# A change to a kernel

A Trainium2 kernel in raw Bass. Each change is traced through the code before it is run; then its result is given, and at the end why.

## The inputs

From the reference program:

~~~python
D_MODEL = 2048
BATCH = 1
SEQ = 256
DEPTH = 2
CHUNK = 64
N_MIXERS = 2
N_FOX = (DEPTH + 1) // 2
N_RWKV = DEPTH // 2
FOX_HEADS = 16
FOX_HEAD_DIM = D_MODEL // FOX_HEADS
Q_BLOCK = 128
RWKV_HEAD_DIM = 64
RWKV_HEADS = D_MODEL // RWKV_HEAD_DIM
DECAY_LORA = 96
AAA_LORA = 96
GATE_LORA = 256
D_FF = 5632
CONV_WIDTH = 3
NORM_EPS = 1e-6
GN_EPS = 64e-5
kernel_name = "hybrid_fox_rwkv7_convffn_adaln"
_drawn_inputs = setup_inputs
def setup_inputs(seed: int = 0) -> dict:
    key = jax.random.key(seed)
    ks = jax.random.split(key, 32)
    D, F, H, N = D_MODEL, D_FF, FOX_HEADS, RWKV_HEAD_DIM
    nrm = lambda k, shape, s: jax.random.normal(k, shape, jnp.float32) * s
    return {
        "x": nrm(ks[0], (BATCH, SEQ, D), 1.0),
        "c": nrm(ks[1], (BATCH, D), 1.0),
        "mod_w": nrm(ks[2], (DEPTH, D, 6 * D), 0.5 * D ** -0.5),
        "mod_b": nrm(ks[3], (DEPTH, 6 * D), 0.01),
        "norm_g": 1.0 + nrm(ks[4], (DEPTH, 4, D), 0.05),
        "fox_w_in": nrm(ks[5], (N_FOX, D, 3 * D + H), D ** -0.5),
        "fox_b_f": jax.random.uniform(ks[6], (N_FOX, H), jnp.float32, 1.0, 5.0),
        "fox_w_out": nrm(ks[7], (N_FOX, D, D), D ** -0.5),
        "rwkv_mu": jax.random.uniform(ks[8], (N_RWKV, 6, D), jnp.float32),
        "rwkv_w0": jax.random.uniform(ks[9], (N_RWKV, D), jnp.float32, -6.0, -1.0),
        "rwkv_w1": nrm(ks[10], (N_RWKV, D, DECAY_LORA), D ** -0.5),
        "rwkv_w2": nrm(ks[11], (N_RWKV, DECAY_LORA, D), 0.1 * DECAY_LORA ** -0.5),
        "rwkv_a0": nrm(ks[12], (N_RWKV, D), 0.1),
        "rwkv_a1": nrm(ks[13], (N_RWKV, D, AAA_LORA), D ** -0.5),
        "rwkv_a2": nrm(ks[14], (N_RWKV, AAA_LORA, D), 0.1 * AAA_LORA ** -0.5),
        "rwkv_g1": nrm(ks[15], (N_RWKV, D, GATE_LORA), D ** -0.5),
        "rwkv_g2": nrm(ks[16], (N_RWKV, GATE_LORA, D), GATE_LORA ** -0.5),
        "rwkv_k_k": 0.85 + nrm(ks[17], (N_RWKV, D), 0.05),
        "rwkv_k_a": 1.0 + nrm(ks[18], (N_RWKV, D), 0.05),
        "rwkv_r_k": nrm(ks[19], (N_RWKV, RWKV_HEADS, N), 0.1),
        "rwkv_w_r": nrm(ks[20], (N_RWKV, D, D), D ** -0.5),
        "rwkv_w_k": nrm(ks[21], (N_RWKV, D, D), D ** -0.5),
        "rwkv_w_v": nrm(ks[22], (N_RWKV, D, D), D ** -0.5),
        "rwkv_w_o": nrm(ks[23], (N_RWKV, D, D), D ** -0.5),
        "rwkv_gn_w": 1.0 + nrm(ks[24], (N_RWKV, D), 0.05),
        "rwkv_gn_b": nrm(ks[25], (N_RWKV, D), 0.01),
        "ffn_w_in": nrm(ks[26], (DEPTH, D, 2 * F), D ** -0.5),
        "ffn_conv_w": nrm(ks[27], (DEPTH, CONV_WIDTH, 2 * F), CONV_WIDTH ** -0.5),
        "ffn_conv_b": nrm(ks[28], (DEPTH, 2 * F), 0.01),
        "ffn_w_out": nrm(ks[29], (DEPTH, F, D), F ** -0.5),
    }
def setup_inputs(seed=0):
    import zlib
    import numpy as np
    out = dict(_drawn_inputs(seed))
    spreads = {}
    factors = {'rwkv_w1': 8.0,
     'rwkv_w2': 8.0,
     'rwkv_a0': 4.289,
     'rwkv_a1': 4.235,
     'rwkv_a2': 4.248,
     'rwkv_gn_w': 4.083,
     'rwkv_gn_b': 8.0,
     'ffn_conv_b': 8.0}
    for name, (base, spread) in spreads.items():
        noise = np.random.default_rng([zlib.crc32(name.encode()), seed]).standard_normal(out[name].shape)
        drawn = base * np.exp(spread * noise) if base else spread * noise
        out[name] = __import__('jax').numpy.asarray(drawn.astype(out[name].dtype))
    for name, factor in factors.items():
        out[name] = (out[name] * factor).astype(out[name].dtype)
    return out
~~~

## The kernel

This version passes the check below. Parts that the changes do not touch are left out, as marked.

~~~python
import math
from contextlib import ExitStack
import numpy as np
import concourse.bass as bass
from concourse import mybir
F32 = mybir.dt.float32
F32R = mybir.dt.float32r
I32 = mybir.dt.int32
ALU = mybir.AluOpType
ACT = mybir.ActivationFunctionType
AX_X = mybir.AxisListType.X
ds = bass.ds
P = 128
D = 2048
S = 256
FF = 5632
KT = D // P
FT = FF // P
TT = S // P
SLAB = 256
# ... lines 21 to 24 left out
CH = S // HD
NR, NH = 4, 4
PIECE_KT = 4
# ... lines 28 to 31 left out
UP_GROUP, UP_GROUPS = 3, 4
# ... lines 33 to 37 left out
C_CONVB = C_CONVW + 6 * 2 * FT
# ... lines 39 to 69 left out
class Phase:
    raw_count = weight_count = unit_count = 0
    ring_count = [0, 0]
# ... lines 73 to 79 stand in the diff
        self.ring0, self.held = list(Phase.ring_count), dict(Phase.holder)
        self.nw, self.units = pattern.count("W"), (len(pattern) - pattern.count("W")) // KT
        self.w_at = [k for k, c in enumerate(pattern) if c == "W"]
        self.m_at = [k for k, c in enumerate(pattern) if c != "W"]
        self.rings = [[k for k, c in enumerate(pattern) if (c == "M") == bool(ring)] for ring in range(2)]
# ... lines 85 to 102 left out
    def done(self, i, k):
        return i * len(self.pattern) + (self.raw0 + k + 1)
# ... lines 105 to 111 left out
    def half(self, w):
        return (self.w0 + w) % NH
    def weight(self, i, w):
        return i * self.nw + (self.w0 + w + 1)
# ... lines 116 to 118 left out
    def __init__(self, sem, names, first=""):
        self.sem, self.names, self.first, self.next = sem, names.split(), first.split(), 0
        assert len(set(self.names + self.first)) == len(self.names + self.first), names
    def inc(self, name):
        n = self.next - len(self.first)
        due = self.first[self.next] if n < 0 else self.names[n % len(self.names)]
        assert due == name, (due, name)
        self.next += 1
        return self.sem, 1
    def at(self, name, i=0):
        if name in self.first:
            return self.sem, self.first.index(name) + 1
        return self.sem, i * len(self.names) + (len(self.first) + self.names.index(name) + 1)
# ... lines 132 to 134 left out
def at_start(i, n):
    return isinstance(i, int) and i == 0 and n <= 0
def spread(w, m, kind="m"):
    out, given = "", 0
    for n in range(w):
        out += "W"
        while given < m * (n + 1) // w:
            out, given = out + kind, given + 1
    return out
def trunk(nc, a, out):
    Phase.raw_count = Phase.weight_count = Phase.unit_count = 0
    Phase.ring_count, Phase.holder = [0, 0], {}
    ph_mod = Phase(4, "Mm" * (KT // 2))
    ph_fox = Phase(8, "WW" + spread(10, KT, "M"), early=2)
# ... lines 149 to 155 stand in the diff
    ph_rkv = [None] + [Phase(4, "W" * 8) for _ in range(2)]
    ph_chunk = Phase(8, "m" * (KT // 2), gemv=1)
# ... lines 158 to 163 stand in the diff
    ctx = ExitStack()
    with ctx:
# ... lines 166 to 169 left out
        O_X = base
        O_XS = O_X + 4 * KT * S
        O_RAW = O_XS + 8 * KT * S
        O_HI = O_RAW + NR * 4096
        O_LO = O_HI + NH * 4096
        O_ACT = O_LO + NH * 4096
        O_SMALL = O_ACT + 8 * FT * S
        def at(name, offset, shape, dt=F32):
            n = 4
            for s in shape[1:]:
                n *= s
            return nc.alloc_sbuf_tensor_at(name, shape, dt, offset=offset), offset + n
# ... lines 182 to 186 left out
        x, _ = at("x", O_X, [P, KT, S])
        xs, _ = at("xs", O_XS, [P, KT, 2, S], F32R)
        y, _ = at("y", O_XS, [P, KT, S])
        sq, _ = at("sq", O_XS + 4 * KT * S, [P, KT, S])
        raw, _ = at("raw", O_RAW, [P, NR, 1024])
        whi, _ = at("whi", O_HI, [P, NH, 4, SLAB], F32R)
        wlo, _ = at("wlo", O_LO, [P, NH, 4, SLAB], F32R)
        act, _ = at("act", O_ACT, [P, FT, 2, S], F32R)
# ... lines 195 to 205 left out
        gain_in = take(small, "gain_in", [P, KT])
        gain_out = take(small, "gain_out", [P, KT])
        rs = take(small, "rs", [P, S])
# ... lines 209 to 218 left out
        tb4, _ = at("tb4", o_macc, [P, 4, S])
# ... lines 220 to 250 left out
        rk, _ = at("rk", O_ACT, [P, KT, 2, S])
        O_V = O_ACT + 8 * KT * S
        O_HB = O_V + 8 * KT * S
        vfm, _ = at("vfm", O_V, [P, KT, S])
        r = [O_HB, O_SMALL]
        hb = take(r, "hb", [P, KT, S + 1])
# ... lines 257 to 259 left out
        ta = take(r, "ta", [LORA, S])
        tg = take(r, "tg", [P, 2, S])
# ... lines 262 to 267 stand in the diff
        U = [P, 2, S]
        sig = take(r1, "sig", [P, 2, 2, S])
# ... lines 270 to 301 left out
        nrb, _ = at("nrb", o_mfin_up, [P, 8, HD])
# ... lines 303 to 308 left out
        ps = [duo[b // 2][:, b % 2, :] for b in range(4)]
# ... lines 310 to 315 left out
        raw_done = sem("raw_done")
        w_hi = sem("w_hi")
        w_used = sem("w_used")
# ... lines 319 to 325 left out
        def steps(name, names, first=""):
# ... lines 327 to 331 left out
        norm = [dict(v=steps(f"norm{n}_v", "rinv gain " + (
# ... lines 333 to 348 left out
                   s1=steps(f"up{n}_s1", "side"), s2=steps(f"up{n}_s2", "side"),
                   u1=steps(f"up{n}_u1", "u"), u2=steps(f"up{n}_u2", "u"),
                   v1=steps(f"up{n}_v1", "p0 p1 c0 c1"), v2=steps(f"up{n}_v2", "p0 p1 c0 c1 prod lo"),
                   z=steps(f"up{n}_z", "zero")) for n in range(2)]
        lo_a = steps("lo_a", "tw ta tg")
        mix_zero = steps("mix_zero", "zero")
        mix_now, mix_sum, mix_hi, mix_lo = (steps(f"mix_{n}", n) for n in ("now", "sum", "hi", "lo"))
# ... lines 356 to 377 left out
        w_rkv = [feat(a[n][0]) for n in ("rwkv_w_r", "rwkv_w_k", "rwkv_w_v")]
        w_o = feat(a["rwkv_w_o"][0])
        w_up = [feat(a["ffn_w_in"][n]) for n in range(2)]
# ... lines 381 to 400 left out
        R_AT = (0, 10, 20, 32)
# ... lines 402 to 406 left out
        def scaled_tile(t):
            return (vb if t // 4 % 2 else tb4)[:, t % 4, :]
        def shift_col(n, t):
            k = MODT * (n // 2) + 3 * KT * (n % 2) + t
            return mod[:, k:k + 1]
        def sums(ph):
            return (sqsum, mfin_up) if ph is ph_up[0] else (macc, mfin)
        def up_weight(n, i, w):
            return i * 8 + (ph_up[n].w0 + w + 1)
# ... lines 416 to 444 left out
        def _(sp):
            def piece(ph, i, k, src, n=None):
                slot = ph.raw(k)
                free = ph.freed(i, k)
                if not isinstance(free, int) or free > 0:
                    sp.wait_ge(raw_done, free)
                dst = slots[slot] if n is None else slots[slot][:, 0:n]
                if len(src.shape) == 3 and src.shape[1] > 1:
                    dst = dst.rearrange("p (k n) -> p k n", k=src.shape[1])
                elif len(src.shape) == 3:
                    dst = dst.rearrange("p (k n) -> p k n", k=1)
                sp.dma_start(dst, src).then_inc(raw_in[slot], 16)
            def stream(ph, i, wsrc, layer=0, tile0=0):
                w = m = 0
                cols = unit_cols.get(ph, 0)
                for k, c in enumerate(ph.pattern):
                    if c == "W":
                        piece(ph, i, k, wsrc(w))
                        w += 1
                    else:
                        u, kt = divmod(m, KT)
                        at_col = i * (cols * ph.units) + (tile0 * P + u * cols)
                        piece(ph, i, k, mod_w[layer][:, kt:kt + 1, ds(at_col, cols)], cols)
                        m += 1
# ... lines 469 to 485 left out
            def out_pieces(ph, wt, per_slab, layer=0, tile0=0):
                def one(i):
                    stream(ph, i, lambda w: wt[:, 4 * (w % per_slab):4 * (w % per_slab) + 4,
                                               ds(i * (4 * SLAB) + (w // per_slab) * SLAB, SLAB)], layer, tile0)
                laps(ph.iters, one)
# ... lines 491 to 499 stand in the diff
                    return
                some(ph_up[0], 0, UP_GROUP)
                some(ph_up_rest, UP_GROUPS * UP_GROUP, 1)
            out_pieces(ph_fox_out, fox_w_out, 4, 0, 80)
            up_pieces(0)
# ... lines 505 to 512 stand in the diff
                elif i == 2:
                    for k in range(4):
                        piece(ph_r, 0, LORA_AT[2][0] + k, g1[:, 4 * k:4 * k + 4, :])
            for j in (1, 2):
                with sp.Fori(0, 4) as i:
                    stream(ph_rkv[j], i, lambda w: w_rkv[j][:, 4 * (w % 4):4 * (w % 4) + 4,
                                                            ds(i * (2 * SLAB) + (w // 4) * SLAB, SLAB)])
            sp.wait_ge(*norm[2]["a"].at("hi7"))
            sp.dma_start(lvl[:, :, :], a["consts"][:, K_LEVEL:K_LEVEL + LEVELS * P].rearrange(
                "p (l s) -> p l s", l=LEVELS)).then_inc(lvl_in, 16)
            def lora_second(i):
                sp.dma_start(lw[0:LORA, 0, :], a["rwkv_w2"][0][:, ds(i * SLAB, SLAB)]).then_inc(lw_in, 16)
                sp.dma_start(lw[0:LORA, 1, :], a["rwkv_a2"][0][:, ds(i * SLAB, SLAB)]).then_inc(lw_in, 16)
                sp.dma_start(lw[:, 2:4, :], a["rwkv_g2"][0].rearrange("(k p) n -> p k n", p=P)[
                    :, :, ds(i * SLAB, SLAB)]).then_inc(lw_in, 16)
# ... lines 528 to 534 left out
            sp.wait_ge(w_used, ph_rkv[2].weight(3, 7))
# ... lines 536 to 556 left out
        def _(pool):
            def sum_squares(n):
                o = outp[n]
                for s in range(NSLAB - 1):
                    pool.wait_ge(*o["a"].at("sq", s))
                    src = sq[:, 2 * s:2 * s + 2, :].rearrange("p t s -> p (t s)")
                    if s == 0:
                        pool.tensor_copy(sqsum[:, :], src).then_inc(*o["g"].inc("add"))
                    else:
                        pool.wait_ge(*o["g"].at("add", s - 1))
                        pool.tensor_tensor(sqsum[:, :], sqsum[:, :], src, ALU.add).then_inc(*o["g"].inc("add"))
# ... lines 568 to 617 left out
        def _(sc):
            def hi(ph, i, w):
                k = ph.w_at[w]
                slot, half = ph.raw(k), ph.half(w)
                sc.wait_ge(raw_in[slot], ph.landed(i, k))
                if not at_start(i, ph.w0 + w + 1 - NH):
                    sc.wait_ge(w_used, ph.weight(i, w - NH))
# ... lines 625 to 631 stand in the diff
                    if ph and w < ph.early:
                        hi(ph, 0, w)
# ... lines 634 to 637 left out
            def x_squares(n, x_ready):
                s = norm[n]
                for g in groups:
                    sc.wait_ge(*x_ready(g))
                    sc.activation(sq[:, 4 * g:4 * g + 4, :], x[:, 4 * g:4 * g + 4, :], ACT.Square).then_inc(
# ... lines 643 to 649 stand in the diff
                    for t in range(2 * r_, 2 * r_ + 2):
# ... lines 651 to 656 stand in the diff
                    slab = i * 4 + s
                    sc.wait_ge(w_used, ph.weight(i, (s + 1) * per_slab - 1))
                    src = ps[s][:, :].rearrange("p (m t) -> p m t", m=2)
                    for m in range(2):
                        gained = {} if n == 3 else dict(scale=gain_out[:, ds(slab * 2 + m, 1)])
                        last = sc.activation(y[:, ds(slab * 2 + m, 1), :].rearrange("p a s -> p (a s)"), src[:, m, :],
                                             ACT.Copy, **gained)
                    last.then_inc(*o["a"].inc("y"))
                    sc.activation(sq[:, ds(slab * 2, 2), :], src, ACT.Square).then_inc(*o["a"].inc("sq"))
# ... lines 666 to 677 left out
                sc.activation(rs[:, :], ps[4][:, 0:S], ACT.Sqrt, bias=eps[0], scale=1.0 / D).then_inc(
# ... lines 679 to 683 left out
            def crow_in(b, r0, n, src):
                nonlocal n_rows
                sc.dma_start(crow[r0:r0 + n, b, :], src).then_inc(rows_in, 16)
# ... lines 687 to 710 left out
            sc.activation(wfh[:, :, :], wf[:, :, :], ACT.Copy).then_inc(*fg_a.inc("hi"))
            def fox_q(i):
                sc.wait_ge(w_used, ph_fox.weight(i, 3))
                sc.activation(qf[:, :, :], ps[0][:, :].rearrange("p (m t) -> p m t", m=2), ACT.Copy,
                              scale=float(P) ** -0.5).then_inc(*fx_a.inc("q"))
            def fox_k(i):
                sc.wait_ge(w_used, ph_fox.weight(i, 7))
                sc.activation(kf[:, :, :], ps[1][:, :].rearrange("p (m t) -> p m t", m=2),
                              ACT.Copy).then_inc(*fx_a.inc("k"))
            def fox_v(i):
                sc.wait_ge(w_used, ph_fox.weight(i, 11))
# ... lines 722 to 730 left out
            def attn_hi(a_):
                sc.wait_ge(*at_pe.at("o", a_))
                for h in range(2):
                    sc.activation(act[:, ds(a_ * 2 + h, 1), 0, :].rearrange("p a s -> p (a s)"), ps[3 + h][:, 0:S],
                                  ACT.Copy).then_inc(*at_a.inc(f"hi{h}"))
            def fox_body(i, first):
                for w in range(12):
# ... lines 738 to 742 left out
                    if w == 7:
                        fox_q(i)
                        if first:
# ... lines 746 to 748 left out
                            sc.activation(gb[:, :], gb[:, :], ACT.Ln, bias=con[0:HEADS, K_ONE:K_ONE + 1]).then_inc(
# ... lines 750 to 758 left out
            early(ph_fox_out, 1, 2)
            attn_hi(7)
            early(ph_fox_out, 3)
# ... lines 762 to 769 stand in the diff
                    sc.wait_ge(*s["u2" if half else "u1"].at("u", i))
                    for m in range(2):
                        c = i * 2 + (half * FT + m)
                        sc.activation(vb[:, 2 * half + m, :], ub[:, 2 * half + m, 2:S + 2], ACT.Identity,
                                      bias=col[:, ds(c + (C_CONVB + 2 * FT * n), 1)],
# ... lines 775 to 779 left out
                def product_hi(i):
                    sc.wait_ge(*s["v2"].at("prod", i))
                    sc.activation(act[:, ds(i * 2, 2), 0, :], vb[:, 2:4, :], ACT.Copy).then_inc(*s["a2"].inc("hi"))
                def body(i, first, ph, j, w0):
                    for w in range(8):
# ... lines 785 to 789 left out
                        if w == 3 and not first:
                            side(i - 1, 1)
                        if w == 4 and not first:
                            taps(i - 1, 1, s["a2"])
                        if w == 6 and not first:
                            product_hi(i - 1)
# ... lines 796 to 802 stand in the diff
                gelu(UP_ITERS - 1)
                side(UP_ITERS - 1, 1)
                taps(UP_ITERS - 1, 1, s["a2"])
                early(ph_down[n], 1, 2)
# ... lines 807 to 817 stand in the diff
                                         ACT.Copy, scale=omu[:, ds(g * 2 + (KT * MIXES[m] + t), 1)])
                last.then_inc(*mix_now.inc("now"))
# ... lines 820 to 833 stand in the diff
                dst = vfm[:, tiles, :] if j == 2 else rk[:, tiles, j, :]
                sc.activation(dst, duo[s][:, :, S:2 * S], ACT.Copy).then_inc(*rk_a[j].inc(f"s{s}"))
            def lora_out(n):
                func, dst, src, name = (
                    (ACT.Tanh, tw[:, :], ps[4][0:LORA, 0:S], "tw"), (ACT.Copy, ta[:, :], ps[5][0:LORA, 0:S], "ta"),
                    (ACT.Sigmoid, tg[:, :, :], ps[6][:, :].rearrange("p (m t) -> p m t", m=2), "tg"))[n]
# ... lines 840 to 847 stand in the diff
                    hi_new(ph_r, 0, R_AT[i] + w)
                    if w == 1 and i:
                        side(0, i - 1, 1, ph_r.weight(0, R_AT[i - 1] + 7))
# ... lines 851 to 853 left out
                        mixed_hi(m, g, g % 4)
                    for g in MIX_NOW[w]:
# ... lines 856 to 862 stand in the diff
            side(0, 3, 1, ph_r.weight(0, R_AT[3] + 7))
            for j in (1, 2):
                def rkv_body(i, first):
                    for w in range(8):
                        hi(ph_rkv[j], i, w)
                        if w == 1 and j == 1:
                            if first:
                                sc.wait_ge(w_used, ph_r.weight(0, 39))
                            sc.wait_ge(*mix_lo.at("lo", i * 2 + (8 * 5 - 1)))
# ... lines 872 to 882 left out
            def sigmoids(i):
                t0 = i * 2
                sc.wait_ge(*hd_pe.at("lora", i))
                for b, nm in enumerate(("sw", "sa")):
                    for p in range(2):
                        sc.activation(sig[:, b, p, :], ps[4 + b][:, p * S:p * S + S], ACT.Tanh,
                                      bias=hw0[:, b, ds(t0 + p, 1)], scale=0.5).then_inc(*hd_a.inc(f"{nm}{p}"))
# ... lines 890 to 908 left out
            def chunk_lap(i, q, prep=True, turn=True, ahead=True):
                n_ = i - 1
                def out(name, bank):
                    if turn:
                        sc.wait_ge(*sc_pe.at(name, n_))
                        sc.activation((rhs_s if name[0] == "r" else sa)[:, :, :].rearrange("p a s -> p (a s)"),
                                      bank[:, 0:2 * HD], ACT.Copy).then_inc(*sc_a.inc(name))
# ... lines 916 to 950 left out
                if turn:
                    sc.wait_ge(*sc_pe.at("var", n_))
                    sc.activation(sd8[:, :], ps[5][:, 8:16], ACT.Sqrt, bias=eps[1], scale=1.0 / HD).then_inc(
# ... lines 954 to 960 left out
                if ahead:
                    gates(i + 1, 1 - q, turn)
                if turn:
                    sc.wait_ge(*sc_v.at("o", n_))
                    sc.activation(act[:, ds(n_ * 2, 2), 0, :], yc[:, :, :], ACT.Copy).then_inc(*sc_a.inc("hi"))
# ... lines 966 to 972 stand in the diff
                sc.wait_ge(*fin_pe.at(f"x{n}"))
                sc.activation(xout[:, n % 2, (n // 2) * 4 * P:(n // 2 + 1) * 4 * P], ps[n % 4][:, :],
                              ACT.Copy).then_inc(*fin_a.inc(f"x{n}"))
        @block.vector
        def _(v):
            def lo(ph, i, w):
                k = ph.w_at[w]
                slot, half = ph.raw(k), ph.half(w)
                v.wait_ge(w_hi, ph.weight(i, w))
                v.tensor_tensor(wlo[:, half, :, :].rearrange("p k n -> p (k n)"), slots[slot],
                                whi[:, half, :, :].rearrange("p k n -> p (k n)").bitcast(F32),
                                ALU.subtract).then_inc(raw_done, 1)
            def adaln(ph, i, m):
                k = ph.m_at[m]
                slot, cols = ph.raw(k), unit_cols[ph]
                u, kt = divmod(m, KT)
                part, full = sums(ph)
                v.wait_ge(raw_in[slot], ph.landed(i, k))
                if kt == 0:
                    if ph is ph_mod:
                        v.wait_ge(*se_v.at("cact"))
                    if not at_start(i, ph.raw0 + k):
                        v.wait_ge(raw_done, ph.done(i, k - 1))
                    v.tensor_scalar(part[:, 0:cols], slots[slot][:, 0:cols], cact[:, 0:1], None,
                                    ALU.mult).then_inc(raw_done, 1)
                    return
                v.wait_ge(raw_done, ph.done(i, ph.m_at[m - 1]))
                if kt == KT - 1 and not at_start(i, ph.unit0 + u):
                    v.wait_ge(mod_summed, ph.unit(i, u - 1))
                v.scalar_tensor_tensor(full[:, 0:cols] if kt == KT - 1 else part[:, 0:cols], slots[slot][:, 0:cols],
                                       cact[:, kt:kt + 1], part[:, 0:cols], ALU.mult, ALU.add).then_inc(raw_done, 1)
# ... lines 1004 to 1008 left out
            def pieces(ph, i, hooks=None, w0=0, n=None):
                w, m, last = -w0, 0, n or ph.nw
# ... lines 1011 to 1017 stand in the diff
                        w += 1
                    else:
# ... lines 1020 to 1022 left out
            def early(ph, *pieces_):
# ... lines 1024 to 1029 left out
                    body(i, False)
            def x_root(n):
                s = norm[n]
# ... lines 1033 to 1039 stand in the diff
                v.wait_ge(mod_written, (ph_mod.unit(3), ph_fox.unit(7), ph_down[0].unit(1), ph_rwkv_out.unit(1))[n])
                v.scalar_tensor_tensor(gain_in[:, :], mod[:, scale:scale + KT], 1.0,
                                       col[:, C_NORM + 64 * layer + 32 * which:C_NORM + 64 * layer + 32 * which + KT],
                                       ALU.add, ALU.mult).then_inc(*s["v"].inc("gain"))
                v.wait_ge(*s["v"].at("gain"))
                for r_ in range(9):
                    if r_ < 8:
# ... lines 1047 to 1054 stand in the diff
                        for t in range(2 * r_ - 2, 2 * r_):
# ... lines 1056 to 1064 stand in the diff
                layer, which = divmod(n, 2)
                gt = MODT * layer + 3 * KT * which + 2 * KT
# ... lines 1067 to 1070 left out
            def residual(n, following):
                o = outp[n]
                v.wait_ge(*o["root"].at("root"))
                v.reciprocal(rs[:, :], rs[:, :]).then_inc(*o["v"].inc("rinv"))
                v.wait_ge(*o["v"].at("rinv"))
                for g in range(5):
# ... lines 1077 to 1081 left out
                    elif g < 4:
                        v.tensor_tensor(y[:, 4 * g:4 * g + 4, :], y[:, 4 * g:4 * g + 4, :],
                                        rs[:, :].unsqueeze(1).broadcast_to([P, 4, S]), ALU.mult).then_inc(
# ... lines 1085 to 1129 left out
            v.wait_ge(*fg_a.at("hi"))
            v.tensor_tensor(wfl[:, :, :], wf[:, :, :], wfh[:, :, :].bitcast(F32), ALU.subtract).then_inc(*fg_v.inc("lo"))
# ... lines 1132 to 1179 left out
            def attn_lo(a_):
                for h in range(2):
                    v.wait_ge(*at_a.at(f"hi{h}", a_))
                    v.tensor_tensor(act[:, ds(a_ * 2 + h, 1), 1, :].rearrange("p a s -> p (a s)"), ps[3 + h][:, 0:S],
                                    act[:, ds(a_ * 2 + h, 1), 0, :].rearrange("p a s -> p (a s)").bitcast(F32),
                                    ALU.subtract).then_inc(*at_v.inc(f"lo{h}"))
# ... lines 1186 to 1219 left out
            def up_proj(n):
                s = up[n]
                v.memset(ub[:, :, 0:2], 0.0).then_inc(*s["z"].inc("zero"))
                def joined(i, half):
                    v.wait_ge(*s["s2" if half else "s1"].at("side", i))
                    u = ub[:, 2 * half:2 * half + 2, 2:S + 2]
                    v.tensor_tensor(u, duo[half][:, :, 0:S], u, ALU.add).then_inc(*s["u2" if half else "u1"].inc("u"))
# ... lines 1227 to 1242 left out
                def product_lo(i):
                    v.wait_ge(*s["a2"].at("hi", i))
                    v.tensor_tensor(act[:, ds(i * 2, 2), 1, :], vb[:, 2:4, :],
                                    act[:, ds(i * 2, 2), 0, :].bitcast(F32), ALU.subtract).then_inc(*s["v2"].inc("lo"))
# ... lines 1247 to 1259 left out
                early(ph_down[n], 0)
                second_half(UP_ITERS - 1)
                early(ph_down[n], 1)
                product_lo(UP_ITERS - 1)
# ... lines 1264 to 1276 stand in the diff
                    last = v.scalar_tensor_tensor(
                        mx[:, buf, t, :], hb[:, ds(g * 2 + t, 1), 0:S].rearrange("p a s -> p (a s)"),
                        col[:, ds(g * 2 + (C_MU + KT * MIXES[m] + t), 1)], mx[:, buf, t, :], ALU.mult, ALU.add)
                last.then_inc(*mix_sum.inc("sum"))
            def mixed_lo(m, g, buf):
# ... lines 1282 to 1292 stand in the diff
                v.wait_ge(*rk_a[j].at(f"s{s}", i))
                v.tensor_tensor(dst, duo[s][:, :, 0:S], dst, ALU.add).then_inc(*rk_v[j].inc(f"s{s}"))
# ... lines 1295 to 1301 stand in the diff
                    for g in MIX_OUT[w]:
                        mixed_lo(m, g, g % 4)
                    for g in MIX_NOW[w]:
                        mixed_sum(m, g, g % 4)
# ... lines 1306 to 1396 left out
            def chunk_lap(i, q, prep=True, turn=True, ahead=True):
# ... lines 1398 to 1420 left out
                def masked(p):
                    if not prep:
                        return
                    bank = ps[p][:, :].rearrange("p (c u s) -> p c u s", c=CH, u=2)
# ... lines 1425 to 1512 left out
                if turn:
                    v.wait_ge(*sc_a.at("hi", n_))
                    v.tensor_tensor(act[:, ds(n_ * 2, 2), 1, :], yc[:, :, :],
                                    act[:, ds(n_ * 2, 2), 0, :].bitcast(F32), ALU.subtract).then_inc(*sc_v.inc("lo"))
# ... lines 1517 to 1523 stand in the diff
        def _(pe):
            def slab(ph, i, w0_, n, bank, src, tokens=False, ready=None, only=None):
                for q in range(n) if only is None else only:
                    w = w0_ + q
                    half = ph.half(w)
                    pe.wait_ge(raw_done, ph.done(i, ph.w_at[w]))
                    for k in range(PIECE_KT):
                        if ready and k % 2 == 0 and ready(2 * q + k // 2):
                            pe.wait_ge(*ready(2 * q + k // 2))
                        kt = PIECE_KT * q + k
                        begin, end = q == 0 and k == 0, q == n - 1 and k == PIECE_KT - 1
                        for m in range(2):
                            for h, (w_, s_) in enumerate(((whi, 0), (whi, 1), (wlo, 0))):
# ... lines 1537 to 1540 left out
                                last = pe.matmul(ps[bank][:, m * S:m * S + S], lhs, rhs,
                                                 start=begin and m == 0 and h == 0, stop=end and h == 2,
                                                 skip_group_check=True)
                    last.then_inc(w_used, 1)
            def paired_slab(ph, i, w0_, bank, src, ready=None):
                for q in range(4):
                    w = w0_ + q
                    half = ph.half(w)
                    pe.wait_ge(raw_done, ph.done(i, ph.w_at[w]))
                    for k in range(PIECE_KT):
                        if ready and k % 2 == 0 and ready(2 * q + k // 2):
                            pe.wait_ge(*ready(2 * q + k // 2))
                        kt = PIECE_KT * q + k
                        for m in range(2):
                            pe.matmul(ps[bank + m][:, :], whi[:, half, k, m * P:m * P + P],
# ... lines 1556 to 1561 stand in the diff
                if ph is ph_chunk:
                    pe.wait_ge(gemv_out, i + 1)
                else:
                    pe.wait_ge(raw_done, ph.done(i, ph.m_at[u * KT + KT - 1]))
                if not at_start(i, ph.unit0 + u):
# ... lines 1567 to 1569 left out
                for t in range(n):
                    last = pe.matmul(pmod[:, t:t + 1], full[:, t * P:t * P + P], ones[:, 0:1], start=True, stop=True,
                                     skip_group_check=True)
# ... lines 1573 to 1580 left out
            def out_proj(n, ph, per_slab, ready, started=False):
                o = outp[n]
                def body(i):
                    for s in range(4):
                        if s == 0 and started and at_start(i, 0):
                            continue
                        slab(ph, i, s * per_slab, per_slab, s, act,
                             ready=(lambda r_: ready if r_ == 2 * per_slab - 2 else None) if s == 0 else None)
# ... lines 1589 to 1624 left out
            def scores(a_):
# ... lines 1626 to 1628 left out
                for h in range(2):
                    for t in range(2):
                        dst = ps[3 + h][:, 0:P] if t == 0 else ps[3 + h][:, P:3 * P]
                        n = P * (t + 1)
                        pe.matmul(dst, qf[:, h, t * P:t * P + P], kf[:, h, 0:n], start=True, stop=False,
                                  skip_group_check=True)
                        for u in range(2):
                            last = pe.matmul(dst, oner[:, :], nsel[:, h, u, 0:n], start=False, stop=u == 1,
                                             skip_group_check=True)
# ... lines 1638 to 1644 left out
            def values(a_):
                pe.wait_ge(*at_v.at("p1", a_))
                pe.wait_ge(*fx_a.at("v", a_))
                for h in range(2):
                    pe.matmul(ps[3 + h][:, 0:S], vt_fox[:, 0, h * P:h * P + P], pt[:, h, 0:S], start=True, stop=False,
                              skip_group_check=True)
# ... lines 1651 to 1653 left out
            def gate_logits():
                pe.wait_ge(*norm[0]["v"].at("lo7"))
                pe.wait_ge(*fg_v.at("lo"))
# ... lines 1657 to 1682 left out
            slab(ph_fox_out, 0, 0, 4, 0, act, only=(2, 3), ready=lambda r_: at_v.at("lo1", 7) if r_ == 6 else None)
            out_proj(0, ph_fox_out, 4, None, started=True)
# ... lines 1685 to 1691 stand in the diff
                up_laps(pe, n, body)
            up_proj(0)
            out_proj(1, ph_down[0], DOWN_PIECES, up[0]["v2"].at("lo", UP_ITERS - 1))
            x_sum(2)
            def lora_in(j):
                for q in range(2):
                    w = LORA_AT[j][0] + q
                    pe.wait_ge(raw_done, ph_r.done(0, w))
                    pe.wait_ge(*mix_lo.at("lo", 8 * (j + 1) + 4 * q + 3))
                    for k in range(8):
                        kt = 8 * q + k
                        for h, (w_, s_) in enumerate(((whi, 0), (whi, 1), (wlo, 0))):
                            wk = w_[:, ph_r.half(w), :, :].rearrange("p k n -> p (k n)")[:, k * LORA:(k + 1) * LORA]
                            last = pe.matmul(ps[4 + j][0:LORA, 0:S], wk, xsb[:, kt, s_, :], start=kt == 0 and h == 0,
# ... lines 1706 to 1713 stand in the diff
                    slab(ph_r, 0, LORA_AT[2][0], 4, 6, xsb, ready=lambda r_: mix_lo.at("lo", 8 * 3 + r_))
            for j in (1, 2):
                with pe.Fori(0, 4) as i:
                    paired_slab(ph_rkv[j], i, 0, 0, mix_to(3 + j), ready=lambda r_: mix_lo.at("lo", 8 * (3 + j) + r_))
                    paired_slab(ph_rkv[j], i, 4, 2, mix_to(3 + j))
# ... lines 1719 to 1752 left out
            def gemv(i, b):
# ... lines 1754 to 1758 left out
                for k in (2 * b, 2 * b + 1):
                    for e in range(2):
                        kt = 2 * k + e
                        g = kt % 4
                        last = pe.matmul(ps[7][32 * g:32 * g + 32, :], cst[:, kt, :],
                                         slots[ph_chunk.raw(k)][:, 512 * e:512 * e + 512], start=b == 0, stop=b == 3,
                                         skip_group_check=True, tile_position=(0, 32 * g))
# ... lines 1766 to 1785 left out
            def chunk_lap(i, q, prep=True, turn=True, ahead=True):
                c_, n_, w = pr_pe, i - 1, 1 - q
                def turned(name, bank, src, *ready):
                    for r_ in ready:
                        pe.wait_ge(*r_)
# ... lines 1791 to 1991 left out
~~~

## The check

Each version is built for the chip and then run in the instruction-level simulator with its race detector on. The run must end, and the outputs must be finite and agree with the reference within bounds. A version can fail by a data race, a semaphore race, a deadlock, NaN or inf, wrong values, a read of memory that it has not written, or a refusal by the build. The simulator fills memory that was never written with NaN and refuses most reads of bytes that still belong to an earlier tile.

## Change 1, to the kernel above

~~~diff
--- before.py
+++ after.py
@@ -73,7 +73,7 @@
     holder = {}
     def __init__(self, iters, pattern, early=0, gemv=0):
         assert pattern[:early] == "W" * early and early <= NH
-        self.early = early
+        self.early, self.ahead = early, 0
         assert (iters == 1 or pattern.count("W") % NH == 0) and (gemv or (len(pattern) - pattern.count("W")) % KT == 0)
         self.iters, self.pattern = iters, pattern
         self.raw0, self.w0, self.unit0 = Phase.raw_count, Phase.weight_count, Phase.unit_count
@@ -149,7 +149,7 @@
     ph_fox_out = Phase(2, "WWWW" + spread(12, KT, "M"), early=4)
     ph_up = [None, None]
     ph_down = [None, None]
-    ph_up[0] = Phase(UP_GROUPS, "WWWW" + spread(UP_GROUP * 8 - 6, KT, "M") + "WW", early=4)
+    ph_up[0] = Phase(UP_GROUPS, "W" * 8 + spread(UP_GROUP * 8 - 10, KT, "M") + "WW", early=4)
     ph_up_rest = Phase(UP_ITERS - UP_GROUPS * UP_GROUP, "W" * 8)
     ph_down[0] = Phase(2, "WWWW" + spread(4 * DOWN_PIECES - 4, KT), early=4)
     ph_r = Phase(1, "W" * 40, early=4)
@@ -158,6 +158,7 @@
     ph_rwkv_out = Phase(2, "WWWW" + spread(12, KT, "M"))
     ph_up[1] = Phase(UP_ITERS, "W" * 8, early=4)
     ph_down[1] = Phase(2, "WWWW" + spread(4 * DOWN_PIECES - 4, KT), early=4)
+    ph_up[0].ahead = ph_up[1].ahead = ph_r.ahead = 8
     unit_cols = {ph_mod: 1024, ph_fox: 768, ph_fox_out: 1024, ph_up[0]: 512, ph_down[0]: 1024, ph_chunk: 512, ph_rwkv_out: 1024, ph_down[1]: 1024}
     unit_tile0 = {ph_mod: 0, ph_fox: 32, ph_fox_out: 80, ph_up[0]: MODT, ph_down[0]: MODT + 16, ph_chunk: MODT + 32, ph_rwkv_out: MODT + 64,
                   ph_down[1]: MODT + 80}
@@ -262,6 +263,7 @@
         mx, e = at("mx", o_macc, [P, 4, 2, S])
         assert e <= fend, (e, fend)
         xsb, _ = at("xsb", O_V, [P, KT, 2, S], F32R)
+        tbm, _ = at("tbm", O_V, [P, 8, S])
         r1 = [O_XS, O_RAW]
         r2 = [O_HI, O_ACT]
         r3 = [O_V + 4 * KT * S, o_hb_end]
@@ -491,9 +493,11 @@
             def up_pieces(n):
                 def some(ph, lap0, per):
                     def one(i):
-                        stream(ph, i, lambda w: w_up[n][:, 4 * (w % 4):4 * (w % 4) + 4,
-                                                        ds(i * (per * SLAB) + ((lap0 + w // 8) * SLAB + (w // 4 % 2) * FF),
-                                                           SLAB)], 1, 0)
+                        def src(w):
+                            q, half = (w // 2, w % 2) if lap0 == 0 and at_start(i, w - 7) else (w % 4, w // 4 % 2)
+                            return w_up[n][:, 4 * q:4 * q + 4,
+                                           ds(i * (per * SLAB) + ((lap0 + w // 8) * SLAB + half * FF), SLAB)]
+                        stream(ph, i, src, 1, 0)
                     laps(ph.iters, one)
                 if n:
                     some(ph_up[1], 0, 1)
@@ -505,8 +509,9 @@
             out_pieces(ph_down[0], w_down[0], DOWN_PIECES, 1, 16)
             for i in range(4):
                 for w in range(8):
-                    piece(ph_r, 0, R_AT[i] + w, w_rkv[0][:, 4 * (w % 4):4 * (w % 4) + 4,
-                                                         (2 * i + w // 4) * SLAB:(2 * i + w // 4 + 1) * SLAB])
+                    q, half = (w % 4, w // 4) if i else (w // 2, w % 2)
+                    piece(ph_r, 0, R_AT[i] + w, w_rkv[0][:, 4 * q:4 * q + 4,
+                                                         (2 * i + half) * SLAB:(2 * i + half + 1) * SLAB])
                 if i < 2:
                     for k in range(2):
                         piece(ph_r, 0, LORA_AT[i][0] + k, (w1, a1)[i][:, 8 * k:8 * k + 8, :], 8 * LORA)
@@ -625,7 +630,7 @@
                 sc.activation(whi[:, half, :, :].rearrange("p k n -> p (k n)"), slots[slot],
                               ACT.Copy).then_inc(w_hi, 1)
             def hi_new(ph, i, w):
-                if not (at_start(i, 0) and w < ph.early):
+                if not (at_start(i, 0) and w < max(ph.early, ph.ahead)):
                     hi(ph, i, w)
             def early(ph, *pieces_):
                 for w in pieces_:
@@ -643,7 +648,7 @@
                         *s["a"].inc(f"sq{g}"))
                 sc.wait_ge(*s["pe"].at("sum"))
                 sc.activation(rs[:, :], ps[3][:, 0:S], ACT.Sqrt, bias=eps[0], scale=1.0 / D).then_inc(*s["a"].inc("root"))
-            def x_hi(n):
+            def x_hi(n, ph=None):
                 s = norm[n]
                 for r_ in range(8):
                     sc.wait_ge(*s["v"].at(f"t{r_}"))
@@ -651,6 +656,8 @@
                         dst = hb[:, t, 1:S + 1] if n == 2 else xs[:, t, 0, :]
                         last = sc.activation(dst, scaled_tile(t), ACT.Identity, bias=shift_col(n, t))
                     last.then_inc(*s["a"].inc(f"hi{r_}"))
+                    if ph and 3 <= r_ < 7:
+                        hi(ph, 0, r_ + 1)
             def out_proj(n, ph, per_slab, following=None):
                 o = outp[n]
                 def result(i, s):
@@ -762,8 +769,8 @@
             out_proj(0, ph_fox_out, 4, ph_up[0])
             def up_proj(n):
                 s = up[n]
-                def side(i, half):
-                    sc.wait_ge(w_used, up_weight(n, i, 4 * half + 3))
+                def side(i, half, first=False):
+                    sc.wait_ge(w_used, up_weight(n, i, 6 + half if first else 4 * half + 3))
                     sc.activation(ub[:, 2 * half:2 * half + 2, 2:S + 2], duo[half][:, :, S:2 * S],
                                   ACT.Copy).then_inc(*s["s2" if half else "s1"].inc("side"))
                 def taps(i, half, steps_):
@@ -796,7 +803,7 @@
                         if w == 7:
                             if first:
                                 sc.wait_ge(*s["z"].at("zero"))
-                            side(i, 0)
+                            side(i, 0, first)
                 up_laps(sc, n, body)
                 taps(UP_ITERS - 1, 0, s["a1"])
                 early(ph_down[n], 0)
@@ -807,11 +814,10 @@
                 product_hi(UP_ITERS - 1)
                 early(ph_down[n], 3)
             x_squares(1, lambda g: outp[0]["v"].at(f"x{g}"))
-            x_hi(1)
+            x_hi(1, ph_up[0])
             up_proj(0)
             out_proj(1, ph_down[0], DOWN_PIECES, ph_r)
             x_squares(2, lambda g: outp[1]["v"].at(f"x{g}"))
-            x_hi(2)
             def mixed_now(m, g, buf):
                 for t in range(2):
                     last = sc.activation(mx[:, buf, t, :], hb[:, ds(g * 2 + t, 1), 1:S + 1].rearrange("p a s -> p (a s)"),
@@ -820,14 +826,21 @@
             def mixed_hi(m, g, buf):
                 sc.wait_ge(*mix_sum.at("sum", g + 8 * m))
                 sc.activation(mix_to(m)[:, ds(g * 2, 2), 0, :], mx[:, buf, :, :], ACT.Copy).then_inc(*mix_hi.inc("hi"))
-            def mix_first():
+            def norm_and_mix():
                 for g in range(9):
                     if g < 8:
+                        sc.wait_ge(*norm[2]["v"].at(f"t{g}"))
+                        for t in (2 * g, 2 * g + 1):
+                            last = sc.activation(hb[:, t, 1:S + 1], tbm[:, t % 8, :], ACT.Identity, bias=shift_col(2, t))
+                        last.then_inc(*norm[2]["a"].inc(f"hi{g}"))
                         if g >= 4:
                             sc.wait_ge(*mix_lo.at("lo", g - 4))
+                        sc.wait_ge(*norm[2]["a"].at(f"hi{g}"))
                         mixed_now(0, g, g % 4)
                     if g:
                         mixed_hi(0, g - 1, (g - 1) % 4)
+                    if 4 <= g < 8:
+                        hi(ph_r, 0, g)
             def side(j, i, s, used):
                 sc.wait_ge(w_used, used)
                 tiles = ds(i * 4 + 2 * s, 2)
@@ -840,8 +853,7 @@
                 at_, count = LORA_AT[n]
                 sc.wait_ge(w_used, ph_r.weight(0, at_ + count - 1))
                 sc.activation(dst, src, func).then_inc(*lo_a.inc(name))
-            sc.wait_ge(*norm[2]["a"].at("hi7"))
-            mix_first()
+            norm_and_mix()
             for i in range(4):
                 m = i + 1
                 for w in range(8):
@@ -856,7 +868,7 @@
                         sc.wait_ge(*mix_lo.at("lo", 8 * m + g - 4))
                         mixed_now(m, g, g % 4)
                     if w == 7:
-                        side(0, i, 0, ph_r.weight(0, R_AT[i] + 3))
+                        side(0, i, 0, ph_r.weight(0, R_AT[i] + (3 if i else 6)))
                 if i < 3:
                     for k in range(LORA_AT[i][1]):
                         hi(ph_r, 0, LORA_AT[i][0] + k)
@@ -966,7 +978,7 @@
             chunk_laps(sc, chunk_head, chunk_lap)
             out_proj(2, ph_rwkv_out, 4, ph_up[1])
             x_squares(3, lambda g: outp[2]["v"].at(f"x{g}"))
-            x_hi(3)
+            x_hi(3, ph_up[1])
             up_proj(1)
             out_proj(3, ph_down[1], DOWN_PIECES)
             for n in range(8):
@@ -1011,7 +1023,7 @@
                 for c in ph.pattern:
                     if c == "W":
                         if 0 <= w < last:
-                            if not (at_start(i, 0) and w0 + w < ph.early):
+                            if not (at_start(i, 0) and w0 + w < max(ph.early, ph.ahead)):
                                 lo(ph, i, w0 + w)
                             if hooks and w in hooks:
                                 hooks[w]()
@@ -1033,7 +1045,7 @@
                 v.wait_ge(*s["a"].at("root"))
                 v.reciprocal(rs[:, :], rs[:, :]).then_inc(*s["v"].inc("rinv"))
                 v.wait_ge(*s["v"].at("rinv"))
-            def x_norm(n):
+            def x_norm(n, ph=None):
                 s = norm[n]
                 layer, which = divmod(n, 2)
                 scale = MODT * layer + 3 * KT * which + KT
@@ -1047,8 +1059,8 @@
                         if r_ >= 4:
                             v.wait_ge(*(s["a"].at(f"hi{r_ - 4}") if n == 2 else s["v"].at(f"lo{r_ - 4}")))
                         for t in range(2 * r_, 2 * r_ + 2):
-                            last = v.scalar_tensor_tensor(scaled_tile(t), x[:, t, :], gain_in[:, t:t + 1], rs[:, :],
-                                                          ALU.mult, ALU.mult)
+                            last = v.scalar_tensor_tensor(tbm[:, t % 8, :] if n == 2 else scaled_tile(t), x[:, t, :],
+                                                          gain_in[:, t:t + 1], rs[:, :], ALU.mult, ALU.mult)
                         last.then_inc(*s["v"].inc(f"t{r_}"))
                     if r_ >= 1 and n != 2:
                         v.wait_ge(*s["a"].at(f"hi{r_ - 1}"))
@@ -1056,9 +1068,17 @@
                             last = v.scalar_tensor_tensor(xs[:, t, 1, :], scaled_tile(t), shift_col(n, t),
                                                           xs[:, t, 0, :].bitcast(F32), ALU.add, ALU.subtract)
                         last.then_inc(*s["v"].inc(f"lo{r_ - 1}"))
+                    if n == 2:
+                        if 1 <= r_ < 9:
+                            mixed_sum(0, r_ - 1, (r_ - 1) % 4)
+                        if r_ >= 2:
+                            mixed_lo(0, r_ - 2, (r_ - 2) % 4)
+                    if ph and 4 <= r_ < 8 and n != 2:
+                        lo(ph, 0, r_)
+                    if ph and 5 <= r_ < 9 and n == 2:
+                        lo(ph, 0, r_ - 1)
                 if n == 2:
-                    v.wait_ge(*s["a"].at("hi7"))
-                    v.wait_ge(*s["v"].at("t7"))
+                    mixed_lo(0, 7, 3)
                 else:
                     v.wait_ge(*s["v"].at("lo7"))
             def gains(n):
@@ -1264,13 +1284,10 @@
                 early(ph_down[n], 2, 3)
                 v.wait_ge(*s["v2"].at("lo", UP_ITERS - 1))
             x_root(1)
-            x_norm(1)
+            x_norm(1, ph_up[0])
             up_proj(0)
             out_proj(1, ph_down[0], ph_r)
             x_root(2)
-            x_norm(2)
-            v.memset(hb[:, :, 0:1], 0.0).then_inc(*mix_zero.inc("zero"))
-            v.wait_ge(*mix_zero.at("zero"))
             def mixed_sum(m, g, buf):
                 v.wait_ge(*mix_now.at("now", g + 8 * m))
                 for t in range(2):
@@ -1282,11 +1299,9 @@
                 v.wait_ge(*mix_hi.at("hi", g + 8 * m))
                 v.tensor_tensor(mix_to(m)[:, ds(g * 2, 2), 1, :], mx[:, buf, :, :],
                                 mix_to(m)[:, ds(g * 2, 2), 0, :].bitcast(F32), ALU.subtract).then_inc(*mix_lo.inc("lo"))
-            for g in range(10):
-                if g < 8:
-                    mixed_sum(0, g, g % 4)
-                if g >= 2:
-                    mixed_lo(0, g - 2, (g - 2) % 4)
+            v.memset(hb[:, :, 0:1], 0.0).then_inc(*mix_zero.inc("zero"))
+            v.wait_ge(*mix_zero.at("zero"))
+            x_norm(2, ph_r)
             def result(j, i, s):
                 tiles = ds(i * 4 + 2 * s, 2)
                 dst = vfm[:, tiles, :] if j == 2 else rk[:, tiles, j, :]
@@ -1295,7 +1310,7 @@
             for i in range(4):
                 m = i + 1
                 for w in range(8):
-                    if i or w >= ph_r.early:
+                    if i:
                         lo(ph_r, 0, R_AT[i] + w)
                     if w == 2 and i:
                         result(0, i - 1, 1)
@@ -1517,7 +1532,7 @@
             chunk_laps(v, chunk_head, chunk_lap)
             out_proj(2, ph_rwkv_out, ph_up[1])
             x_root(3)
-            x_norm(3)
+            x_norm(3, ph_up[1])
             up_proj(1)
             out_proj(3, ph_down[1])
         @block.tensor
@@ -1556,6 +1571,22 @@
                                       src[:, kt, :, :].rearrange("p u s -> p (u s)"), start=kt == 0, stop=False,
                                       skip_group_check=True)
                             last = pe.matmul(ps[bank + m][:, 0:S], wlo[:, half, k, m * P:m * P + P], src[:, kt, 0, :],
+                                             start=False, stop=kt == KT - 1, skip_group_check=True)
+                    last.then_inc(w_used, 1)
+            def first_slabs(ph, src, ready):
+                for w in range(8):
+                    half = ph.half(w)
+                    pe.wait_ge(raw_done, ph.done(0, ph.w_at[w]))
+                    for k in range(PIECE_KT):
+                        kt = PIECE_KT * (w // 2) + k
+                        if w % 2 == 0 and k % 2 == 0:
+                            pe.wait_ge(*ready(kt // 2))
+                        for m in range(2):
+                            bank = ps[2 * (w % 2) + m]
+                            pe.matmul(bank[:, :], whi[:, half, k, m * P:m * P + P],
+                                      src[:, kt, :, :].rearrange("p u s -> p (u s)"), start=kt == 0, stop=False,
+                                      skip_group_check=True)
+                            last = pe.matmul(bank[:, 0:S], wlo[:, half, k, m * P:m * P + P], src[:, kt, 0, :],
                                              start=False, stop=kt == KT - 1, skip_group_check=True)
                     last.then_inc(w_used, 1)
             def adaln_sum(ph, i, u=0):
@@ -1685,7 +1716,10 @@
             x_sum(1)
             def up_proj(n):
                 def body(i, first, ph, j, w0):
-                    paired_slab(ph, j, w0, 0, xs, ready=(lambda r_: norm[2 * n + 1]["v"].at(f"lo{r_}")) if first else None)
+                    if first:
+                        first_slabs(ph, xs, lambda r_: norm[2 * n + 1]["v"].at(f"lo{r_}"))
+                        return
+                    paired_slab(ph, j, w0, 0, xs)
                     paired_slab(ph, j, w0 + 4, 2, xs)
                     if n == 0 and ph is ph_up[0] and w0 == 8 * (UP_GROUP - 1):
                         adaln_sum(ph, j)
@@ -1706,8 +1740,11 @@
                                              stop=kt == KT - 1 and h == 2)
                     last.then_inc(w_used, 1)
             for i in range(4):
-                paired_slab(ph_r, 0, R_AT[i], 0, xs, ready=None if i else lambda r_: mix_lo.at("lo", r_))
-                paired_slab(ph_r, 0, R_AT[i] + 4, 2, xs)
+                if i:
+                    paired_slab(ph_r, 0, R_AT[i], 0, xs)
+                    paired_slab(ph_r, 0, R_AT[i] + 4, 2, xs)
+                else:
+                    first_slabs(ph_r, xs, lambda r_: mix_lo.at("lo", r_))
                 if i < 2:
                     lora_in(i)
                 elif i == 2:
~~~

### Trace

1. The hunks, in order.
- `Phase.__init__`: new field `ahead`, 0 by default.
- `ph_up[0]` pattern: `"W" * 8 + spread(UP_GROUP * 8 - 10, KT, "M") + "WW"`. `ahead = 8` for `ph_up[0]`, `ph_up[1]` and `ph_r`.
- New SBUF name `tbm` at `O_V`, [P, 8, S].
- SP: the first eight weights of the up phases and of `ph_r` are fetched with `q, half = w // 2, w % 2`.
- ACT: `hi_new` limit; `x_hi(n, ph)` converts weights 4..7; `side` waits weight 6 on the first lap; `norm_and_mix` fuses norm 2 with mix 0.
- DVE: `pieces` limit; `x_norm(n, ph)` does `lo` of weights 4..7 and, for n == 2, the mixing; the memset of `hb` column 0 moves earlier.
- PE: `first_slabs` on banks 0..3 replaces two `paired_slab` calls.

2. Pattern counts. The W total is 8 + 14 + 2 = 24 = UP_GROUP * 8, as before (4 + 18 + 2). The M total stays KT = 16. `pattern.count("W") % NH == 0` holds. No M lies among the first eight pieces, so `raw_done` for weights 0..7 is eight consecutive increments. That matters because DVE now issues `lo` 4..7 inside `x_norm` before any `adaln` of the phase. Each M still runs from `pieces`, after weight 8 at the earliest. The order holds.

3. Does the data fetched match what PE multiplies? SP: w=0 gives q 0, half 0; w=1 gives q 0, half 1; w=5 gives q 2, half 1; w=7 gives q 3, half 1. PE: `kt = PIECE_KT * (w // 2) + k`, bank `2 * (w % 2) + m`. For w=5 that is kt 8..11, banks 2 and 3, the second half. They agree, and for `ph_r` too. The up-phase choice needs `at_start(i, w - 7)`, so an integer i == 0 on SP's first lap. The body of `laps` is left out; `freed(i, k)` is tested with `isinstance(free, int)`, and `held` records the previous phase's slots, which fits a first lap traced with an integer. Weight 8 (w=8, not at start) gives w % 4 = 0, half 0, at column `w // 8` = 1: the old form, read by `paired_slab`.

4. PSUM groups. `start=kt == 0` fires at w=0 for banks 0 and 1, and at w=1 for banks 2 and 3. By the Trainium skill's PSUM page a starting matmul clears the bits of its bank only, so interleaving four banks clears nobody else's sums. The 512-column start sets both halves, and the `wlo` product adds on `[:, 0:S]`. Stops come at kt = 15, in w=6 and w=7. Correct.

5. Does bank 3 collide with the norm sum, which `Sqrt` reads from `ps[3]`? PE's w=0 waits `lo0` and `lo1` (or `mix_lo`), which DVE issues after waiting `root`. w=1 follows on PE, so the read is over. The projection results in banks 0..3 were read by ACT before x was formed, hence before `root`. Closed.

6. `side(i, 0, first)`: waits `up_weight(n, 0, 6)` = w0 + 7. After that count PE is only in w=7, banks 2 and 3, while ACT reads `duo[0]`. The second half waits weight 7. For `ph_r`, `R_AT[0] + 6` and `R_AT[0] + 7` do the same. No count is early.

7. Deadlock in norms 1 and 3?
- ACT r_=3: `hi3`, then weight 4, waiting `w_used` of weight 0. PE w=0 needs `lo0` and `lo1`, done by DVE at r_=2.
- DVE r_=4: t4, `lo3` (needs hi3), then `lo` of weight 4, whose `w_hi` ACT issued after hi3.
- ACT r_=5: t5, hi5, weight 6, waiting weight 2; PE w=2 needs `lo2`, `lo3`, both by DVE r_=4.
- ACT r_=6: weight 7, waiting weight 3, which has no further ready wait.
- DVE r_=7: t7, lo6, `lo` of weight 7; r_=8: lo7.

PE w=6 needs lo7, but nobody in the loop waits for w=4 or later. No cycle. The raw slots are released by the same `raw_done` counts.

8. Buffers of the early conversions. Weight 4 uses half (w0 + 4) % 4, that of weight 0; ACT waits `w_used`. DVE's write of `wlo` there waits `w_hi`, which follows that ACT wait, so it is ordered after PE's read. Skips agree: ACT and DVE both drop w < 8 at lap 0, and `ph_r` drops them on DVE by `if i:`. Each weight is converted exactly once.

9. Deadlock in norm 2?
- DVE r_=1: t1, sum 0 (needs now 0). ACT g=0: t0, hi0, now 0.
- ACT g=3: now 3, mixed_hi 2, needing sum 2 from DVE r_=3.
- DVE r_=4: t4 waits hi0; sum 3; mixed_lo 2.
- ACT g=4: t4, hi4, mix_lo 0 (from r_=2), now 4, mixed_hi 3, weight 4, which needs PE w=0 and so mix_lo 0 and 1 (r_=3).
- DVE r_=5: t5, sum 4 (now 4 exists), mixed_lo 3, `lo` of weight 4.
- ACT g=6: weight 6 needs PE w=2, mix_lo 2 and 3: by DVE r_=5.
- DVE r_=8: sum 7, mixed_lo 6, weight 7; then mixed_lo 7 after ACT's g=8 mixed_hi 7.

Every wait points to an earlier instruction.

10. Data hazards there. `mixed_now` reads `hb` written by ACT itself; `norm[2]["a"].at(f"hi{g}")` is waited first. DVE's `mixed_sum` reads the same `hb` after `mix_now`, issued behind that wait. `hb[:, :, 0:1]` is zeroed and waited on DVE before `x_norm(2, ph_r)`. `mx[g % 4]` is rewritten after `mix_lo` g-4. The step sequences keep their order: t0..t7, hi0..hi7, eight each of now, sum, hi and lo.

11. `tbm`. It covers 8 * 256 * 4 = 8192 bytes at `O_V`, inside the old `act` tiles and under `xsb` tiles 0..3. PE's last reads of `act` come before the results of projection 1, hence before `root`. Slot t % 8 is rewritten at r_ >= 4 after `hi{r_-4}`. If mix 1 goes to `xsb`, its first ACT write comes after ACT waited hi7, the last read of `tbm`. Was the new place needed? `tb4` and `mx` share `o_macc`, so yes, and both users now have separate bytes.

12. `mx` is now written while DVE still reads `rs`, `gain_in` and x. The first two are taken from the small pool apart from the mixing area; the exact offset of `o_macc` is left out. `macc` and `mfin` of `ph_down[0]` are finished because DVE waits `mod_written` for its unit 1 before `gain`, and ACT's first mix follows t0. mix 0 lands in `xs`, over `y` and `sq`, both consumed before `root` or before x.

13. Names: `mixed_sum` and `mixed_lo` are defined before `x_norm(2, ph_r)` runs, as closures of the same function. `norm_and_mix` follows `mixed_now` and `mixed_hi`. Operands keep the previous forms and engines.

14. Forecast: no fault is found. The riskiest new access is PE's early writes to banks 2 and 3 with weights in the new order; they are closed by `pe.wait_ge(*ready(kt // 2))` and the matching `q, half` on SP. What remains is the unseen body of `laps` and the place of `o_macc`. A pass is expected.

Verdict before the run: it passes the check (chance of passing: 86 in 100).

### Result

The version passed the check. It also gave the right result on a Trainium2 chip.

## Why change 1 passed

A near version failed with a data race:

~~~text
RaceCondition: Single-core race (core 0)
READ(raw2_103) without proper synchronization with prior op WRITE(raw2_103) that updates raw_in4 to 800, but this READ only waited on raw_in4 >= 784. The prior op is SDMA packets on HWDGE queue of SP (qSPDynamicHW) engines 0,1,2,3,4,5,6,7,8,9,10,11,12,13,14,15 (#368 on engine 0).
Prior Instruction I-780 :  SP DMACopy wait:S[raw_done]>=359 out=[dt.float32@raw2_103_set:[[4096, 128], [1, 512]]] in=[dt.float32@in_mod_w_set+31457280:[[12288, 128], [1, 512]]] queue=qSPDynamicHW mode=Copy oob_is_err=True cce_op=AluOpType.bypass single_packet=False ant_dge_precooked=True  update:S[raw_in4]+=16
[cut]
~~~

From that version to this one:

~~~diff
--- before.py
+++ after.py
@@ -150,5 +150,5 @@
     ph_up = [None, None]
     ph_down = [None, None]
-    ph_up[0] = Phase(UP_GROUPS, "WWWW" + spread(UP_GROUP * 8 - 6, KT, "M") + "WW", early=4)
+    ph_up[0] = Phase(UP_GROUPS, "W" * 8 + spread(UP_GROUP * 8 - 10, KT, "M") + "WW", early=4)
     ph_up_rest = Phase(UP_ITERS - UP_GROUPS * UP_GROUP, "W" * 8)
     ph_down[0] = Phase(2, "WWWW" + spread(4 * DOWN_PIECES - 4, KT), early=4)
~~~

The order of `raw_done` was the easiest thing to break. `done` numbers pieces by place in the pattern, and `SP` frees a ring slot on `raw_done`. `x_norm` now runs `lo` for weights 4 to 7 before `pieces` runs any `adaln`, so the first eight pieces must all be weights. `"W" * 8 + spread(UP_GROUP * 8 - 10, KT, "M") + "WW"` ensures that: the first `M` is piece 9.

The near version kept `"WWWW" + spread(UP_GROUP * 8 - 6, KT, "M") + "WW"`. Its pieces 6 and 8 are `M`, weight 6 is piece 7 and weight 7 is piece 9. `lo` of weights 6 and 7 then increments `raw_done` before both `M` pieces are read, so the count runs up to two ahead and no longer names the pieces read.

The message fits. The `SP` copy waits `raw_done` >= 359 and loads 512 columns of `mod_w`, `ph_up[0]`'s width. Its offset 31457280 is layer 1, row 512, hence kt 4. The reader had waited `raw_in4` >= 784 while that copy brings 800, so it wanted the earlier content. The reader is likely an `adaln` on DVE; the message does not name it. The deciding rule, that counts follow pattern order, comes from the code; the message shows the result.

The trace in hindsight. The forecast was right. Step 2 decided it: no `M` among the first eight pieces, so `raw_done` for weights 0 to 7 rises in pattern order. The recount agrees: 8 + 14 + 2 = 24 weights, 16 `M` pieces, the first `M` after weight 8. Step 14 ranked the writes to banks 2 and 3 as riskiest, though the near failure lay in the order that step 2 checked. Steps 3 and 12 rested in part on the unprinted body of `laps` and on the offset of `o_macc`; the pass settles both doubts for this version, and the chip run also gave the right result.

To carry over. When work on some pieces is hoisted ahead of a loop that counts completions by place in a pattern, check that no other kind of piece stands before the hoisted ones in that pattern, since a slot's release rests on that count.
